# A change to a kernel

A Trainium2 kernel in Tile for eight cores. Each change is traced through the code before it is run; then its result is given, and at the end why.

## The reference

~~~python
import jax, jax.numpy as jnp
from jax import lax
import numpy as np
D_MODEL = 4096
BATCH = 1
SEQ = 256
DEPTH = 1
MEM_LEN = 256
HEAD_DIM = 128
DIL_GROUPS = ((128, 1), (512, 4), (2048, 16))
ATTN_WIDTH = 3 * D_MODEL // 8
CONV_WIDTH = 3 * D_MODEL // 8
XATTN_WIDTH = D_MODEL // 4
MIX_WIDTH = ATTN_WIDTH + CONV_WIDTH + XATTN_WIDTH
N_ATTN_HEADS = ATTN_WIDTH // HEAD_DIM
HEADS_PER_DIL = N_ATTN_HEADS // len(DIL_GROUPS)
N_XATTN_HEADS = 4
XATTN_HEAD_DIM = XATTN_WIDTH // N_XATTN_HEADS
CONV_K = 3
IN_COLS = 4 * ATTN_WIDTH + 4 * CONV_WIDTH + 2 * XATTN_WIDTH
BLOCK = 128
ROPE_THETA = 10000.0
EPS = 1e-6
NEG_INF = -1e30
kernel_name = "hybrid_dilated_conv_memory_layer"
def rms_norm(x, g):
    x32 = x.astype(jnp.float32)
    y = x32 * lax.rsqrt(jnp.mean(x32 * x32, axis=-1, keepdims=True) + EPS)
    return (y * g.astype(jnp.float32)).astype(x.dtype)
def rope(x, pos):
    half = x.shape[-1] // 2
    inv = 1.0 / (ROPE_THETA ** (jnp.arange(half, dtype=jnp.float32) / half))
    ang = pos.astype(jnp.float32)[:, None] * inv[None, :]
    cos = jnp.cos(ang)[:, None, :]
    sin = jnp.sin(ang)[:, None, :]
    x32 = x.astype(jnp.float32)
    x1, x2 = x32[..., :half], x32[..., half:]
    return jnp.concatenate([x1 * cos - x2 * sin, x2 * cos + x1 * sin], axis=-1).astype(x.dtype)
def dilated_window_attention(q, k, v, window, dilation):
    b, s, h, dh = q.shape
    steps = window // dilation
    L = s // dilation
    nb = -(-L // BLOCK)
    Lp = nb * BLOCK
    bd = b * dilation
    def to_sub(t):
        t = t.reshape(b, L, dilation, h, dh).transpose(0, 2, 1, 3, 4).reshape(bd, L, h, dh)
        return jnp.pad(t, ((0, 0), (0, Lp - L), (0, 0), (0, 0)))
    def band(t):
        tp = jnp.pad(t, ((0, 0), (BLOCK, 0), (0, 0), (0, 0))).reshape(bd, nb + 1, BLOCK, h, dh)
        return jnp.concatenate([tp[:, :-1], tp[:, 1:]], axis=2)
    qb = to_sub(q).reshape(bd, nb, BLOCK, h, dh)
    kb = band(to_sub(k))
    vb = band(to_sub(v))
    scores = jnp.einsum('znqhd,znkhd->znhqk', qb, kb,
                        preferred_element_type=jnp.float32) * (dh ** -0.5)
    qi = jnp.arange(BLOCK)[:, None]
    kk = jnp.arange(2 * BLOCK)[None, :]
    dist = qi + BLOCK - kk
    key_pos = (jnp.arange(nb)[:, None, None] - 1) * BLOCK + kk[None]
    valid = (dist >= 0) & (dist <= steps) & (key_pos >= 0)
    scores = jnp.where(valid[None, :, None], scores, NEG_INF)
    lse = jax.nn.logsumexp(scores, axis=-1)
    p = jnp.exp(scores - lse[..., None])
    out = jnp.einsum('znhqk,znkhd->znqhd', p.astype(v.dtype), vb)
    out = out.reshape(b, dilation, Lp, h, dh)[:, :, :L].transpose(0, 2, 1, 3, 4).reshape(b, s, h, dh)
    lse = lse.transpose(0, 1, 3, 2).reshape(b, dilation, Lp, h)[:, :, :L]
    lse = lse.transpose(0, 2, 1, 3).reshape(b, s, h)
    return out, lse
def short_conv(u, w):
    s = u.shape[1]
    up = jnp.pad(u, ((0, 0), (CONV_K - 1, 0), (0, 0)))
    y = up[:, 0:s] * w[0]
    for j in range(1, CONV_K):
        y = y + up[:, j:j + s] * w[j]
    return y
def memory_cross_attention(q, mk, mv):
    scores = jnp.einsum('bshd,bmhd->bhsm', q, mk,
                        preferred_element_type=jnp.float32) * (q.shape[-1] ** -0.5)
    p = jax.nn.softmax(scores, axis=-1)
    return jnp.einsum('bhsm,bmhd->bshd', p.astype(mv.dtype), mv)
def setup_float32(seed: int = 0) -> dict:
    key = jax.random.key(0)
    ks = jax.random.split(key, 10)
    f32 = jnp.float32
    x = jax.random.normal(ks[0], (BATCH, SEQ, D_MODEL), f32)
    mem = jax.random.normal(ks[1], (BATCH, MEM_LEN, D_MODEL), f32)
    pre_norm = 1.0 + 0.05 * jax.random.normal(ks[2], (DEPTH, D_MODEL), f32)
    w_in = jax.random.normal(ks[3], (DEPTH, D_MODEL, IN_COLS), f32) * D_MODEL ** -0.5
    conv_w = jax.random.normal(ks[4], (DEPTH, CONV_K, CONV_WIDTH), f32) * CONV_K ** -0.5
    mem_norm = 1.0 + 0.05 * jax.random.normal(ks[5], (DEPTH, D_MODEL), f32)
    w_mem_kv = jax.random.normal(ks[6], (DEPTH, D_MODEL, 2 * XATTN_WIDTH), f32) * D_MODEL ** -0.5
    w_out = jax.random.normal(ks[7], (DEPTH, MIX_WIDTH, D_MODEL), f32) * MIX_WIDTH ** -0.5
    post_norm = 1.0 + 0.05 * jax.random.normal(ks[8], (DEPTH, D_MODEL), f32)
    return {"x": x, "mem": mem, "pre_norm": pre_norm, "w_in": w_in, "conv_w": conv_w,
            "mem_norm": mem_norm, "w_mem_kv": w_mem_kv, "w_out": w_out,
            "post_norm": post_norm}
def reference_float32(x, mem, pre_norm, w_in, conv_w, mem_norm, w_mem_kv, w_out, post_norm):
    b, s, _ = x.shape
    m_len = mem.shape[1]
    pos = jnp.arange(s)
    mem_pos = jnp.arange(m_len)
    sizes = (ATTN_WIDTH,) * 4 + (CONV_WIDTH,) * 4 + (XATTN_WIDTH,) * 2
    split_pts = [int(c) for c in np.cumsum(sizes)[:-1]]
    for layer in range(DEPTH):
        h = rms_norm(x, pre_norm[layer])
        proj = h @ w_in[layer]
        q_a, k_a, v_a, z_a, u_c, b_c, c_c, z_c, q_x, z_x = jnp.split(proj, split_pts, axis=-1)
        q_a = rope(q_a.reshape(b, s, N_ATTN_HEADS, HEAD_DIM), pos)
        k_a = rope(k_a.reshape(b, s, N_ATTN_HEADS, HEAD_DIM), pos)
        v_a = v_a.reshape(b, s, N_ATTN_HEADS, HEAD_DIM)
        outs, lses = [], []
        for g, (window, dil) in enumerate(DIL_GROUPS):
            sl = slice(g * HEADS_PER_DIL, (g + 1) * HEADS_PER_DIL)
            o, l = dilated_window_attention(q_a[:, :, sl], k_a[:, :, sl], v_a[:, :, sl], window, dil)
            outs.append(o)
            lses.append(l)
        o = jnp.stack(outs, axis=2)
        alpha = jax.nn.softmax(jnp.stack(lses, axis=2), axis=2)
        y_attn = (o * alpha[..., None].astype(o.dtype)).reshape(b, s, ATTN_WIDTH)
        y_attn = y_attn * jax.nn.silu(z_a)
        y_conv = b_c * short_conv(c_c * u_c, conv_w[layer]) * jax.nn.silu(z_c)
        mkv = rms_norm(mem, mem_norm[layer]) @ w_mem_kv[layer]
        mk, mv = jnp.split(mkv, 2, axis=-1)
        mk = rope(mk.reshape(b, m_len, N_XATTN_HEADS, XATTN_HEAD_DIM), mem_pos)
        mv = mv.reshape(b, m_len, N_XATTN_HEADS, XATTN_HEAD_DIM)
        qx = rope(q_x.reshape(b, s, N_XATTN_HEADS, XATTN_HEAD_DIM), pos + m_len)
        y_x = memory_cross_attention(qx, mk, mv).reshape(b, s, XATTN_WIDTH) * jax.nn.silu(z_x)
        y = jnp.concatenate([y_attn, y_conv, y_x], axis=-1) @ w_out[layer]
        x = x + rms_norm(y, post_norm[layer])
    return x
_drawn_inputs = setup_float32
def setup_float32(seed=0):
    import zlib
    import numpy as np
    out = dict(_drawn_inputs(seed))
    spreads = {}
    factors = {'mem_norm': 8.0}
    for name, (base, spread) in spreads.items():
        noise = np.random.default_rng([zlib.crc32(name.encode()), seed]).standard_normal(out[name].shape)
        drawn = base * np.exp(spread * noise) if base else spread * noise
        out[name] = __import__('jax').numpy.asarray(drawn.astype(out[name].dtype))
    for name, factor in factors.items():
        out[name] = (out[name] * factor).astype(out[name].dtype)
    return out
def setup_inputs():
    return {k: jnp.asarray(v).astype(jnp.bfloat16) for k, v in setup_float32(0).items()}
def reference(**inputs):
    out = reference_float32(**{k: v.astype(jnp.float32) for k, v in inputs.items()})
    return jax.tree.map(lambda v: v.astype(jnp.bfloat16), out)
~~~

## The kernel

This version passes the check below. Parts that the changes do not touch are left out, as marked.

~~~python
from contextlib import ExitStack
import ml_dtypes
import numpy as np
import concourse.bass as bass
from concourse import mybir
from concourse.libnrt import (
    PhysicalAddress,
    get_dma_mask_from_physical,
    logical_to_physical_core_id,
)
BF = mybir.dt.bfloat16
F32 = mybir.dt.float32
F16 = mybir.dt.float16
ALU = mybir.AluOpType
ACTF = mybir.ActivationFunctionType
AX = mybir.AxisListType
POOL = mybir.EngineType.Pool
EPS = 1e-6
D = 4096
S = 256
DEPTH_A = 5
DEPTH_B = 4
DEPTH_C = 3
KT = 32
def input_shard_spec():
    chip = ("core_a", "core_b", "hbm")
    return {
        "w_out": (None, None, chip),
        "post_norm": (None, chip),
        "mem": (None, None, chip),
        "mem_norm": (None, chip),
        "w_mem_kv": (None, chip, None),
    }
def _rope_tables():
    def cs(half, pos):
        inv = 1.0 / (10000.0 ** (np.arange(half, dtype=np.float64) / half))
        ang = inv[:, None] * np.asarray(pos, np.float64)[None, :]
        return np.cos(ang), np.sin(ang)
# ... lines 39 to 52 left out
def _masks():
    out = np.zeros((2, 128, 3, S), np.float32)
    j = np.arange(S)[None, :]
    for h in range(2):
        i = np.arange(128)[:, None] + 128 * h
        for g, dil in enumerate((1, 4, 16)):
            d = i - j
            ok = (d >= 0) & (d % dil == 0) & (d // dil <= 128)
            out[h, :, g, :] = np.where(ok, 0.0, -1e30)
    return out.reshape(2, 128, 3 * S)
def _arm_targets(arm, n=4):
    node = arm.node_id_4
    r = arm.logical % 8
    chip = arm.logical - r
    got = {}
    for q in range(n):
        ph = logical_to_physical_core_id(chip + r - r % n + q, node, trn_type="TRN2")
        got[q] = (
            PhysicalAddress.from_phys(ph),
            get_dma_mask_from_physical(int(arm) % 128, ph),
        )
    return r, got
def _split_engines(masks, counts):
    taken, got = 0, []
    for mask, n in zip(masks, counts):
        free = [e for e in range(16) if mask >> e & 1 and not taken >> e & 1][:n]
        assert len(free) == n, (masks, counts)
        m = sum(1 << e for e in free)
        taken |= m
        got.append(m)
    return got
def kernel(tc, ins, outs):
    nc = tc.nc
# ... lines 86 to 89 left out
    w_out = ins["w_out"][0]
    conv_w = ins["conv_w"][0]
    pre = ins["pre_norm"]
    memn = ins["mem_norm"]
    post = ins["post_norm"]
    out = outs[0][0]
# ... lines 96 to 104 left out
    sel_np[1, :, 1] = 0.5
    sel_d = nc.inline_tensor(sel_np, name="sel_tab")
    def core_idx(eng):
        pid = eng.partition_id()
        return eng.snap(pid // 2), eng.snap(pid // 4), eng.snap(pid % 4), eng.snap(pid % 2)
    with ExitStack() as es:
        consts = es.enter_context(tc.sbuf_pool(name="consts", bufs=1))
        wpool = es.enter_context(tc.sbuf_pool(name="wts", bufs=10))
        big = es.enter_context(tc.sbuf_pool(name="big", bufs=1))
        work = es.enter_context(tc.sbuf_pool(name="work", bufs=2))
        one = es.enter_context(tc.sbuf_pool(name="one", bufs=1))
        psum = es.enter_context(tc.psum_pool(name="ps", bufs=6))
        psum_t = es.enter_context(tc.psum_pool(name="pst", bufs=2))
        can1 = one.tile([128, 2816], BF, name="can1")
        can2 = one.tile([128, 2, 2, 2, 128], BF, name="can2")
        yAall = one.tile([128, 8, 5, 128], BF, name="yAall")
        can3 = one.tile([128, 2, 258], BF, name="can3")
        can4 = one.tile([128, 258], BF, name="can4")
        yTall = one.tile([128, 8, 2, 128], BF, name="yTall")
        yHall = one.tile([128, 8, 128], BF, name="yHall")
        mall = big.tile([128, 8, 516], BF, name="mall", tag="f0")
        mmsg = big.tile([128, 8, 516], BF, name="mmsg", tag="f1")
        ces = ExitStack()
        cc = ces.enter_context(
            tc.collective(
                replica_groups=groups,
                shared_outs=[t[:] for t in (can1, can2, can3, can4, yAall, yTall, yHall, mall)],
                sems=8,
            )
        )
        gam = consts.tile([64, 128], BF, name="gam")
        nc.vector.memset(gam[:], 0.0)
        ident = consts.tile([128, 128], BF, name="ident")
        nc.scalar.dma_start(out=ident[:], in_=ident_d[:, :])
        nc.scalar.dma_start(out=gam[0:32, :], in_=pre[0].rearrange("(j p) -> j p", p=128))
        nc.scalar.dma_start(out=gam[32:36, :], in_=memn[0].rearrange("(j p) -> j p", p=128))
        j_s, s_s, m_s, h_s = core_idx(nc.sync)
        j_a, s_a, m_a, h_a = core_idx(nc.scalar)
        mhalf = consts.tile([128, 2], F32, name="mhalf")
        nc.gpsimd.memset(mhalf[:], -0.5)
        gcv = consts.tile([16, 128], BF, name="gcv")
        nc.vector.memset(gcv[:], 0.0)
        for t in range(3):
            nc.scalar.dma_start(
                out=gcv[5 * t : 5 * t + 3, :], in_=conv_w[:, bass.ds(j_a * 384 + t * 128, 128)]
            )
        sel = consts.tile([128, 2], F32, name="sel")
        nc.scalar.dma_start(
            out=sel[:], in_=sel_d[bass.ds(h_a, 1)].rearrange("o p s -> p (o s)")
        )
        xn = [big.tile([128, D], BF, name="xn%d" % t) for t in range(2)]
        mn = one.tile([128, 2, 512], BF, name="mn", tag="mn")
        loads = []
        def load(dst, src, depth):
            ins_ = nc.sync.dma_start(out=dst, in_=src)
            if len(loads) >= depth:
                tc.add_manual_dep(
                    ins_.ins, loads[-depth].ins.name,
                    mybir.DependencyInfo(mybir.DependencyClass.Sync, mybir.DependencyReason.DATA),
                    reason="bounded queue",
                )
            loads.append(ins_)
        m_v = mem.rearrange("(t p) d -> p t d", p=128)
        wa = w_in[:, 0:6144].rearrange("(kt p) (m g s c) -> p kt m g s c", p=128, m=4, g=3, s=2)
# ... lines 169 to 173 left out
        identf = consts.tile([128, 128], F32, name="identf")
        tab = consts.tile([128, 6, S], F32, name="rope")
        tab16 = consts.tile([128, 6, S], F16, name="rope16")
        mask = consts.tile([128, 3 * S], BF, name="mask")
        gpost = consts.tile([128, 512], BF, name="gpost")
        def load_x(c):
            for t in range(2):
                load(
                    xn[t][:, c * 512 : (c + 1) * 512],
                    x[t * 128 : (t + 1) * 128, c * 512 : (c + 1) * 512],
                    DEPTH_A,
                )
        load(mn[:], m_v, DEPTH_A)
        w2 = []
        for c in range(2):
            w = wpool.tile([128, 4, 1024], BF, name="w")
# ... lines 190 to 197 left out
        for c in range(8):
            w = wpool.tile([128, 4, 1024], BF, name="w")
            ks = slice(4 * c, 4 * c + 4)
            for g in range(3):
                load(
                    w[:, :, g * 256 : (g + 1) * 256],
                    wa[:, ks, bass.ds(m_s, 1), g, bass.ds(s_s, 1), :].rearrange(
                        "p k o i d -> p k (o i d)"
                    ), DEPTH_A)
                if g == (1 if c == 0 else 0) and c < 7:
                    load_x(c + 1)
            load(
                w[:, :, 768:1024],
                wx[
                    :, ks, bass.ds(mq_s, 1), bass.ds(s_s, 1), bass.ds(h_s, 1), :
                ].rearrange("p k o i b d -> p k (o i b d)"), DEPTH_A)
            w1.append(w)
            if c == 2:
                load(identf[:], identf_d[:, :], DEPTH_A)
                load(
                    tab16[:, 4:6],
                    rope_d[bass.ds(m_s, 1), 4:6].rearrange("o t p s -> p (o t) s"),
                    DEPTH_A,
                )
            if c == 5:
                load(
                    tab16[:, 0:4],
                    rope_d[bass.ds(m_s, 1), 0:4].rearrange("o t p s -> p (o t) s"),
                    DEPTH_A,
                )
        load(
            mask[:], mask_d[bass.ds(h_s, 1)].rearrange("o p s -> p (o s)"), DEPTH_A)
        w3 = []
        k0 = 0
        while k0 < KT:
            n = min(5, KT - k0)
            w = wpool.tile([128, n, 2, 384], BF, name="w")
            for ka, kb in ((0, 3), (3, 5)) if n > 3 else ((0, n),):
                for q in range(2):
                    load(
                        w[:, ka:kb, q, :],
                        wc[
                            :, k0 + ka : k0 + kb, bass.ds(2 * q + h_s, 1),
                            bass.ds(j_s * 384, 384),
                        ].rearrange("p k o c -> p k (o c)"),
                        DEPTH_B,
                    )
            w3.append(w)
            k0 += n
        load(gpost[:], post[0:1, :].partition_broadcast(128), DEPTH_B)
        w5 = []
        cv = w_out[1536:3072].rearrange("(j t p) c -> p j t c", t=3, p=128)
        rows = [
# ... lines 251 to 255 left out
        for pair in rows:
            w = wpool.tile([128, 8, 512], BF, name="w")
            for e in range(4):
                load(
                    w[:, 2 * e : 2 * e + 2],
                    pair[e // 2][:, 2 * (e % 2) : 2 * (e % 2) + 2, :],
                    DEPTH_C,
                )
            w5.append(w)
        nc.gpsimd.tensor_scalar(gpost[:], gpost[:], float(D) ** 0.5, None, op0=ALU.mult)
        wz = consts.tile([128, 256], BF, name="wz")
        nc.vector.memset(wz[:], 0.0)
        wps = psum_t.tile([128, 256], F32, name="tp")
        for n in range(14):
            nc.tensor.matmul(wps[:], lhsT=wz[:, 0:128], rhs=wz[:], start=True, stop=True)
        gps = psum_t.tile([128, 64], BF, name="tp")
        nc.tensor.transpose(gps[:], gam[:], ident[0:64, 0:64])
        gT = consts.tile([128, 64], F32, name="gT")
        nc.vector.tensor_copy(gT[:], gps[:])
        xT = big.tile([128, KT, S], BF, name="xT")
        def transpose_in(src, c0, dst, g, split=False):
            tp = psum_t.tile([128, 4, S], BF, name="tp")
            for k in range(4):
                for t in range(2):
                    col = c0 + k * 128
                    nc.tensor.transpose(
                        tp[:, k, t * 128 : (t + 1) * 128], src(t)[:, col : col + 128], ident[:]
                    )
            if split:
                for k in range(4):
                    nc.vector.tensor_scalar(
                        dst[:, k], tp[:, k], g[:, k : k + 1], None, op0=ALU.mult
                    )
                return
            nc.vector.tensor_tensor(
                out=dst, in0=tp[:], in1=g.unsqueeze(2).to_broadcast([128, 4, S]), op=ALU.mult
            )
        pe_order = ExitStack()
        pe_order.enter_context(tc.manual_schedule(engines={mybir.EngineType.PE, mybir.EngineType.Activation, mybir.EngineType.DVE}))
        def x_in(c):
            transpose_in(lambda t: xn[t], c * 512, xT[:, 4 * c : 4 * c + 4, :], gT[:, 4 * c : 4 * c + 4])
        def rstd(ss, nm):
            v = one.tile([128, 2], F32, name=nm + "v")
            nc.vector.tensor_scalar(v[:], ss[:], 1.0 / D, EPS, op0=ALU.mult, op1=ALU.add)
            nc.gpsimd.tensor_tensor(out=v[:], in0=v[:], in1=mhalf[:], op=ALU.pow)
            rb = one.tile([128, 2, 128], F32, name=nm + "rb", tag="rb")
            nc.vector.tensor_copy(rb[:], v[:].unsqueeze(2).to_broadcast([128, 2, 128]))
            return rb
        def on_all(rb, nm):
            bps = psum_t.tile([128, S], F32, name="tp")
            for t in range(2):
                nc.tensor.matmul(
                    bps[:, t * 128 : (t + 1) * 128], lhsT=rb[:, t], rhs=identf[:],
                    start=True, stop=True,
                )
            rbc = one.tile([128, S], F32, name=nm + "rbc")
            nc.vector.tensor_copy(rbc[:], bps[:])
            return rbc
        xsp = one.tile([128, 2, 8], F32, name="xsp")
        def x_sq(c):
            for t in range(2):
                junk = one.tile([128, 1024], BF, name="junk", tag="ctz")
                nc.scalar.activation(
                    junk[:, 0:512], xn[t][:, c * 512 : (c + 1) * 512], ACTF.Square,
                    accum_out=xsp[:, t, c : c + 1],
                )
        def th(ap):
            return ap.rearrange("p (t s) -> p t s", t=2)
        def rope_pair(a0, a1, cos, sin, outs_):
            for o, (p, q, op) in enumerate(((a0, a1, ALU.subtract), (a1, a0, ALU.add))):
                t1 = work.tile([128, 2, S], F32, name="t1")
                t2 = work.tile([128, 2, S], F32, name="t2")
                nc.vector.tensor_tensor(out=t1[:, 0], in0=p, in1=cos, op=ALU.mult)
                nc.vector.tensor_tensor(out=t2[:, 0], in0=q, in1=sin, op=ALU.mult)
                nc.vector.tensor_tensor(out=outs_[o], in0=th(t1[:, 0]), in1=th(t2[:, 0]), op=op)
        def group_exchange(dst_tile, moves, recv):
            for arm in tc.SwitchCoreId([POOL], n=256):
# ... lines 333 to 335 left out
                cc.remote_dma_fused(
                    [
                        bass.RemoteDMATransfer(
                            dma_engine_mask=m,
                            srcs=[s_],
                            dsts=[
                                bass.Dst(
                                    d_, rid=tgt[q][0].rid, pnc=tgt[q][0].pnc, write_sem=recv.sem
                                )
                            ],
                            alu_op=bass.HOSTGEN_ALU_COPY,
                        )
                        for (q, d_, s_, _), m in zip(lst, ms)
                    ]
                )
            cc.wait_inc(recv, 16, acquire=[dst_tile[:]])
        def f2(ap):
            return ap.rearrange("p a b -> p (a b)")
        def f3(ap):
            return ap.rearrange("p a b c -> p (a b c)")
        mT = one.tile([128, 4, S], BF, name="mT", tag="mR")
        transpose_in(lambda t: mn[:, t], 0, mT[:], gT[:, 32:36], True)
        for j in range(8):
            ps = psum.tile([128, 2, S], F32, name="acc")
            for k in range(4):
                for u in range(2):
                    col = (j % 4) * 256 + u * 128
                    nc.tensor.matmul(
                        ps[:, u, :], lhsT=w2[j // 4][:, k, col : col + 128], rhs=mT[:, k, :],
                        start=(k == 0 and u == 0), stop=(k == 3), skip_group_check=True,
                    )
            q, s_, b = j // 4, j // 2 % 2, j % 2
            dst = mmsg[:, 4 * s_ + 2 * (1 - q) + b, 0:512]
            if j % 2:
                nc.scalar.copy(dst, ps[:].rearrange("p u s -> p (u s)"))
            else:
                nc.vector.tensor_copy(dst, ps[:].rearrange("p u s -> p (u s)"))
            if j == 5:
                x_in(0)
        ms = one.tile([128, 2], F32, name="ms")
        for t in range(2):
            junk = one.tile([128, 1024], BF, name="junk", tag="ctz")
            nc.scalar.activation(
                junk[:, 0:512], mn[:, t, :], ACTF.Square, accum_out=ms[:, t : t + 1]
            )
        msb = ms[:].unsqueeze(1).to_broadcast([128, 8, 2])
        nc.vector.tensor_copy(mmsg[:, :, 512:514], msb)
        nc.vector.tensor_tensor(
            out=mmsg[:, :, 514:516], in0=msb, in1=mmsg[:, :, 512:514], op=ALU.subtract
        )
        inc = cc.remote_dma_broadcast_einops(
# ... lines 387 to 389 left out
        msum = one.tile([128, 2, S], F32, name="msum", tag="sc")
        mem_rows = {}
        def mem_sum(u):
            nc.vector.tensor_reduce(
                msum[:, u, :],
                mall[:, :, u * S : (u + 1) * S].rearrange("p r s -> p s r"),
                axis=AX.X,
                op=ALU.add,
            )
        def mem_rms():
            mss = one.tile([128, 2], F32, name="mss")
            nc.vector.tensor_reduce(
                mss[:],
                mall[:, :, 512:516].rearrange("p r (a t) -> p t r a", t=2),
                axis=AX.XY,
                op=ALU.add,
            )
            return rstd(mss, "m")
        def mem_tab(rb):
            rm = on_all(rb, "m")
            for q in range(4, 6):
                nc.gpsimd.tensor_tensor(out=tab[:, q, :], in0=tab16[:, q, :], in1=rm[:], op=ALU.mult)
        def mem_rope():
            mM = one.tile([128, 2, 2, 128], BF, name="mM", tag="mn")
            rope_pair(
                msum[:, 0, :], msum[:, 1, :], tab[:, 4, :], tab[:, 5, :],
                [mM[:, :, 0, :], mM[:, :, 1, :]],
            )
            def moves2(m):
                d_ = f3(can2[:, 1 - m // 2])
                return [(2 * (m % 2) + h, d_, f3(mM[:]), 8) for h in range(2)]
            group_exchange(can2, moves2, cc.sems[2])
        acc1 = [psum.tile([128, 2, S], F32, name="acc") for _ in range(4)]
        x_sq(0)
        for c in range(8):
# ... lines 425 to 436 left out
            if c == 6:
                xss = one.tile([128, 2], F32, name="xss")
                nc.vector.tensor_reduce(xss[:], xsp[:], axis=AX.X, op=ALU.add)
                rbx = rstd(xss, "x")
            if c == 7:
                rx = on_all(rbx, "x")
                for q in range(4):
                    nc.gpsimd.tensor_tensor(
                        out=tab[:, q, :], in0=tab16[:, q, :], in1=rx[:], op=ALU.mult
                    )
            steps = [(k, u) for k in range(4) for u in range(8)]
            if c in (0, 7):
                steps = [(k, 2 * v + e) for v in range(4) for k in range(4) for e in range(2)]
            for n_, (k, u) in enumerate(steps):
                if c == 0 and n_ == 8:
                    x_in(1)
                kk = 4 * c + k
                nc.tensor.matmul(
                    acc1[u // 2][:, u % 2, :],
                    lhsT=w1[c][:, k, u * 128 : (u + 1) * 128],
                    rhs=xT[:, kk, :],
                    start=(kk == 0 and u % 2 == 0),
                    stop=(kk == KT - 1),
                    skip_group_check=True,
                )
        mR = one.tile([128, 2, 2, 3, 128], BF, name="mR", tag="mR")
        mX = one.tile([128, 2, 2, 128], BF, name="mX")
        def acc(u):
            return acc1[u // 2][:, u % 2, :]
        for g in range(3):
            t1 = work.tile([128, 2, S], F32, name="t1")
            t2 = work.tile([128, 2, S], F32, name="t2")
            def tb(q, lo, hi):
                return tab[lo:hi, q, :].unsqueeze(1).to_broadcast([hi - lo, 2, S])
            nc.vector.tensor_tensor(out=t1[:], in0=acc1[g][:], in1=tb(0, 0, 128), op=ALU.mult)
            nc.vector.tensor_tensor(
                out=t2[0:64], in0=acc1[g][64:128], in1=tb(1, 0, 64), op=ALU.mult
            )
            nc.vector.tensor_tensor(
                out=t2[64:128], in0=acc1[g][0:64], in1=tb(1, 64, 128), op=ALU.mult
            )
            for a in range(2):
                nc.gpsimd.tensor_tensor(
                    out=mR[:, a, :, g, :], in0=th(t1[:, a]), in1=th(t2[:, a]), op=ALU.add
                )
        rope_pair(
            acc(6), acc(7), tab[:, 2, :], tab[:, 3, :], [mX[:, :, 0, :], mX[:, :, 1, :]]
        )
        cQ, cK, cV = can1[:, 0:384], can1[:, 384:1152], can1[:, 1152:1920]
        cZ, cQX, cZX = can1[:, 1920:2304], can1[:, 2304:2560], can1[:, 2560:2816]
        def moves1(m):
            lst = []
            for q in range(4):
                a, h = divmod(q, 2)
                if m in (1, 2):
                    lst.append((q, cK if m == 1 else cV, f3(mR[:, a]), 3))
                else:
                    lst.append((q, cQ if m == 0 else cZ, f2(mR[:, a, h]), 3))
            for h in range(2):
                lst.append((2 * (m % 2) + h, cQX if m < 2 else cZX, f2(mX[:, h]), 2))
            return lst
        group_exchange(can1, moves1, cc.sems[1])
        yA = one.tile([128, 5, 128], BF, name="yA")
        def softmax(sc_ap, n, scale, nm):
            nmx = one.tile([128, 1], F32, name=nm + "nmx")
            nc.vector.tensor_reduce(nmx[:], sc_ap, axis=AX.X, op=ALU.max, negate=True)
            if scale != 1.0:
                nc.vector.tensor_scalar(nmx[:], nmx[:], scale, None, op0=ALU.mult)
            p = one.tile([128, n], BF, name=nm + "p")
            ssum = one.tile([128, 1], F32, name=nm + "sum")
            nc.scalar.activation(
                p[:], sc_ap, ACTF.Exp, bias=nmx[:], scale=scale, accum_out=ssum[:]
            )
            rs = one.tile([128, 1], F32, name=nm + "rs")
            nc.vector.reciprocal(rs[:], ssum[:])
            dg = one.tile([128, 128], BF, name=nm + "dg")
            nc.vector.tensor_scalar(dg[:], ident[:], rs[:], None, op0=ALU.mult)
            return p, dg
        att = {}
        def self_scores():
# ... lines 517 to 519 left out
            sc = one.tile([128, 3, S], F32, name="sc", tag="sc")
            sps0 = psum.tile([128, 2, S], F32, name="acc")
            sps1 = psum.tile([128, 2, S], F32, name="acc")
# ... lines 523 to 536 left out
            vps = psum_t.tile([128, 6, 128], BF, name="tp")
# ... lines 538 to 540 left out
            vt = one.tile([128, 6, 128], BF, name="vt")
            nc.vector.tensor_copy(vt[:], vps[:])
            att.update(p=p, dg=dg, vt=vt)
        def self_probs():
            p, dg = att["p"], att["dg"]
            pT = one.tile([128, 6, 128], BF, name="pT")
            for half in range(2):
                pps = psum.tile([128, 3, 128], F32, name="acc")
# ... lines 549 to 555 left out
            zz = one.tile([128, 5, 128], F32, name="zz")
# ... lines 557 to 567 left out
        def self_out():
            vt, pT, zz = att["vt"], att["pT"], att["zz"]
            ops = psum.tile([128, 3, 128], F32, name="acc")
# ... lines 571 to 580 left out
        def mem_scores():
# ... lines 582 to 584 left out
            xps = psum.tile([128, S], F32, name="acc")
# ... lines 586 to 592 left out
            mvps = psum_t.tile([128, 4, 128], BF, name="tp")
# ... lines 594 to 596 left out
            mvt = one.tile([128, 4, 128], BF, name="mvt")
            nc.vector.tensor_copy(mvt[:], mvps[:])
            att.update(px=px, dgx=dgx, mvt=mvt)
        def mem_probs():
            px, dgx = att["px"], att["dgx"]
            pxps = psum.tile([128, 2, 128], F32, name="acc")
            for t in range(2):
                nc.tensor.matmul(
                    pxps[:, t, :], lhsT=px[:, t * 128 : (t + 1) * 128], rhs=dgx[:],
                    start=True, stop=True, skip_group_check=True,
                )
            pxT = one.tile([128, 2, 128], BF, name="pxT")
            nc.scalar.copy(pxT[:], pxps[:])
            att.update(pxT=pxT)
        def mem_out():
            mvt, pxT, zz = att["mvt"], att["pxT"], att["zz"]
            oxps = psum.tile([128, 2, 128], F32, name="acc")
# ... lines 614 to 627 left out
        def conv_half(a0, a1, n, nm):
            rb_ = rx[:].unsqueeze(1).to_broadcast([128, n, S])
            bz = one.tile([128, n, S], F32, name="cbz")
            nc.vector.tensor_tensor(out=bz[:], in0=a1, in1=rb_, op=ALU.mult)
            tz = one.tile([128, n, S], F32, name="ctz", tag="ctz")
# ... lines 633 to 638 left out
            pr = one.tile([128, n, 2 + S], BF, name=nm + "pr")
            nc.vector.memset(pr[:, :, 0:2], 0.0)
            nc.vector.tensor_tensor(out=pr[:, :, 2 : 2 + S], in0=a0, in1=bz[:], op=ALU.mult)
            return pr
        def conv_moves(pr, dst, n):
            def moves(m):
                h = m % 2
# ... lines 646 to 658 left out
        def conv_y(src, ts, y):
            for src_, t, y_ in zip(src, ts, y):
                cwt = gcT[:, 5 * t : 5 * t + 3]
                tmp = work.tile([128, 128], F32, name="ccv")
                nc.vector.tensor_scalar(tmp[:], src_[:, 0:128], cwt[:, 0:1], None, op0=ALU.mult)
                for j in (1, 2):
                    nc.vector.scalar_tensor_tensor(
                        out=tmp[:], in0=src_[:, j : j + 128], scalar=cwt[:, j : j + 1], in1=tmp[:],
                        op0=ALU.mult, op1=ALU.add,
                    )
                nc.vector.tensor_tensor(out=y_, in0=tmp[:], in1=src_[:, 130:258], op=ALU.mult)
        gps = psum_t.tile([128, 16], BF, name="tp")
        nc.tensor.transpose(gps[:], gcv[:], ident[0:16, 0:16])
        gcT = consts.tile([128, 16], F32, name="gcT")
        nc.vector.tensor_copy(gcT[:], gps[:])
        acc3 = [psum.tile([128, 2, S], F32, name="acc") for _ in range(2)]
        hooks = {21: self_scores, 24: mem_scores, 28: self_probs, 31: mem_probs}
        for kk in range(KT):
            if kk in hooks:
                hooks[kk]()
            for q in range(2):
                for t in range(2):
                    nc.tensor.matmul(
                        acc3[q][:, t, :],
                        lhsT=w3[kk // 5][:, kk % 5, q, t * 128 : (t + 1) * 128],
                        rhs=xT[:, kk, :],
                        start=(kk == 0 and t == 0),
                        stop=(kk == KT - 1),
                        skip_group_check=True,
                    )
        dT = [can3[:, t] for t in range(2)]
        def conv_T_half():
            prT = conv_half(acc3[0][:], acc3[1][:], 2, "T")
            group_exchange(can3, conv_moves(prT, dT, 2), cc.sems[4])
        def conv_T_out():
            yT = one.tile([128, 2, 128], BF, name="yT")
            conv_y(dT, (0, 1), [yT[:, t] for t in range(2)])
            inc = cc.remote_dma_broadcast_einops(
                yTall[:], yT[:], remote_sem=cc.sems[5], repeat="R p t s -> S p R t s"
            )
            cc.wait_inc(cc.sems[5], inc, acquire=[yTall[:]])
        acc4 = psum.tile([128, 2, S], F32, name="acc")
        hooks = {2: self_out, 4: mem_out, 5: conv_T_half}
        for kk in range(KT):
            if kk in hooks:
                hooks[kk]()
            for q in range(2):
                nc.tensor.matmul(
                    acc4[:, q, :],
                    lhsT=w3[kk // 5][:, kk % 5, q, 256:384],
                    rhs=xT[:, kk, :],
                    start=(kk == 0 and q == 0),
                    stop=(kk == KT - 1),
                    skip_group_check=True,
                )
        prH = conv_half(acc4[:, 0:1, :], acc4[:, 1:2, :], 1, "H")
        group_exchange(can4, conv_moves(prH, [can4[:]], 1), cc.sems[7])
        def conv_H_out():
            yH = one.tile([128, 128], BF, name="yH")
            conv_y([can4[:]], (2,), [yH[:]])
            inc = cc.remote_dma_broadcast_einops(
                yHall[:], yH[:], remote_sem=cc.sems[6], repeat="R p s -> S p R s"
            )
            cc.wait_inc(cc.sems[6], inc, acquire=[yHall[:]])
        conv_T_out()
        conv_H_out()
        po = [psum.tile([128, 512], F32, name="acc") for _ in range(2)]
        def project(t, lo_, hi_):
            order = []
            for kt in range(12):
                order.append((kt // 8, kt % 8, yAall[:, 2 * (kt % 4) + t, kt // 4, :]))
            for kt in range(8):
                order.append(
                    (1 + kt // 4, (4 + kt) % 8, yAall[:, 2 * (kt // 2) + t, 3 + kt % 2, :])
                )
            for u in range(2):
                for j in range(4):
                    order.append((2 + u, 4 * (1 - u) + j, yTall[:, 2 * j + t, u, :]))
            for j in range(4):
                order.append((3, 4 + j, yHall[:, 2 * j + t, :]))
            for n in range(lo_, hi_):
                c, k, lhsT = order[n]
                nc.tensor.matmul(
                    po[t][:], lhsT=lhsT, rhs=w5[c][:, k, :], start=(n == 0), stop=(n == 31)
                )
        project(0, 0, 20)
        project(1, 0, 16)
        project(0, 20, 28)
        ces.close()
        fin = [big.tile([128, 8, 516], BF, name="fin%d" % t, tag="f%d" % t) for t in range(2)]
        ces = ExitStack()
        cc = ces.enter_context(
            tc.collective(replica_groups=groups, shared_outs=[f[:] for f in fin], sems=2)
        )
        def gather(t):
            msg = work.tile([128, 514], BF, name="msg")
            sqj = one.tile([128, 1024], BF, name="junk", tag="ctz")
            pss = work.tile([128, 1], F32, name="pss")
            nc.scalar.activation(sqj[:, 0:512], po[t][:], ACTF.Square, accum_out=pss[:])
            nc.vector.tensor_tensor(out=msg[:, 0:512], in0=po[t][:], in1=gpost[:], op=ALU.mult)
            nc.vector.tensor_copy(msg[:, 512:513], pss[:])
            nc.vector.scalar_tensor_tensor(
                out=msg[:, 513:514], in0=pss[:], scalar=D * EPS / 8, in1=msg[:, 512:513],
                op0=ALU.add, op1=ALU.subtract,
            )
            recv = cc.sems[t]
            for arm in tc.SwitchCoreId([POOL], n=256):
                r, tgt = _arm_targets(arm, 8)
                def send(q, slots, n):
                    pa, mask = tgt[q]
                    ms = _split_engines([mask] * len(slots), [n] * len(slots))
                    cc.remote_dma_fused(
                        [
                            bass.RemoteDMATransfer(
                                dma_engine_mask=m,
                                srcs=[msg[:]],
                                dsts=[
                                    bass.Dst(
                                        fin[t][:, slot, 0:514], rid=pa.rid, pnc=pa.pnc,
                                        write_sem=recv.sem,
                                    )
                                ],
                                alu_op=bass.HOSTGEN_ALU_COPY,
                            )
                            for slot, m in zip(slots, ms)
                        ]
                    )
                send(0, [r], 8)
                if r:
                    for e in range(4):
                        send(r, [2 * e, 2 * e + 1], 8)
            cc.wait_inc(recv, 64, acquire=[fin[t][:]])
        def scale_of(t):
            parts = fin[t][:, :, 512:514]
            v = work.tile([128, 1], F32, name="fv")
            nc.vector.tensor_reduce(v[:], parts, axis=AX.XY, op=ALU.add)
            nc.gpsimd.tensor_tensor(out=v[:], in0=v[:], in1=mhalf[:, 0:1], op=ALU.pow)
            return v
        def store(t, r0, n, ot):
            nc.sync.dma_start(
                out=out[t * 128 : (t + 1) * 128, r0 * 512 : (r0 + n) * 512],
                in_=ot[:, 0:n].rearrange("p r c -> p (r c)"),
            )
        def finish(t, v, r0, n):
            ot = wpool.tile([128, 4, 512], BF, name="w")
            nc.vector.scalar_tensor_tensor(
                out=ot[:, 0:n],
                in0=fin[t][:, r0 : r0 + n, 0:512],
                scalar=v[:],
                in1=xn[t][:, r0 * 512 : (r0 + n) * 512].rearrange("p (r c) -> p r c", r=n),
                op0=ALU.mult,
                op1=ALU.add,
            )
            store(t, r0, n, ot)
        def finish_pe(t, v, r0, n):
            dv = one.tile([128, 128], BF, name="dv")
            nc.vector.tensor_scalar(dv[:], ident[:], v[:], None, op0=ALU.mult)
            ot = wpool.tile([128, 4, 512], BF, name="w")
            for r in range(r0, r0 + n):
                ps = psum.tile([128, 512], F32, name="acc")
                nc.tensor.matmul(
                    ps[:], lhsT=ident[:], rhs=xn[t][:, r * 512 : (r + 1) * 512],
                    start=True, stop=False,
                )
                nc.tensor.matmul(
                    ps[:], lhsT=dv[:], rhs=fin[t][:, r, 0:512], start=False, stop=True
                )
                nc.scalar.copy(ot[:, r - r0], ps[:])
                if (r - r0) % 2:
                    nc.sync.dma_start(
                        out=out[t * 128 : (t + 1) * 128, (r - 1) * 512 : (r + 1) * 512],
                        in_=ot[:, r - r0 - 1 : r - r0 + 1].rearrange("p r c -> p (r c)"),
                    )
        project(0, 28, 32)
        gather(0)
        project(1, 16, 32)
        gather(1)
        for t in range(2):
            v = scale_of(t)
            finish_pe(t, v, 4, 4)
            finish(t, v, 0, 2)
            finish(t, v, 2, 2)
# ... lines 841 to 843 left out
~~~

## The check

Each version is built for the chip and then run in the instruction-level simulator with its race detector on. The run must end, and the outputs must be finite and agree with the reference within bounds. A version can fail by a data race, a semaphore race, a deadlock, NaN or inf, wrong values, a read of memory that it has not written, or a refusal by the build. The simulator fills memory that was never written with NaN and refuses most reads of bytes that still belong to an earlier tile. Tile gives a tile its slot at its first write; tiles of one tag take their slots in the order in which the code first writes them, while other ready work may be reordered; a deadlock over slots is found when the kernel is built. The race detector takes semaphore waits and drains, with what follows from them, as order. Queue order serves between TensorE's matmuls and transposes, except in the row-tile case below; on another engine it does not order a compute instruction's write after an earlier compute instruction's read, whatever the distance. It also counts as data races, when nothing orders them, two engines on one PSUM bank and 32-partition quadrant, reads included; two matmuls from different row tiles of one tiling mode into one bank and quadrant; and two Pool instructions in which different Q7 cores both read or both write the same 16 partitions, the cores being counted from each operand's start partition. A wait on an engine's compute instruction covers its earlier compute instructions. Most reads of SBUF or PSUM bytes last written under another tensor's name are refused, padding included.

## Change 1, to the kernel above

~~~diff
--- before.py
+++ after.py
@@ -132,32 +132,34 @@
                 sems=8,
             )
         )
-        gam = consts.tile([64, 128], BF, name="gam")
-        nc.vector.memset(gam[:], 0.0)
+        gam = consts.tile([32, 128], BF, name="gam")
+        gmm = consts.tile([4, 128], BF, name="gmm")
         ident = consts.tile([128, 128], BF, name="ident")
+        nc.scalar.dma_start(out=gmm[:], in_=memn[0].rearrange("(j p) -> j p", p=128))
         nc.scalar.dma_start(out=ident[:], in_=ident_d[:, :])
-        nc.scalar.dma_start(out=gam[0:32, :], in_=pre[0].rearrange("(j p) -> j p", p=128))
-        nc.scalar.dma_start(out=gam[32:36, :], in_=memn[0].rearrange("(j p) -> j p", p=128))
+        nc.scalar.dma_start(out=gam[:], in_=pre[0].rearrange("(j p) -> j p", p=128))
+        eps = consts.tile([128, 1], F32, name="eps")
+        nc.gpsimd.memset(eps[:], EPS)
         j_s, s_s, m_s, h_s = core_idx(nc.sync)
-        j_a, s_a, m_a, h_a = core_idx(nc.scalar)
+        j_p, s_p, m_p, h_p = core_idx(nc.gpsimd)
         mhalf = consts.tile([128, 2], F32, name="mhalf")
         nc.gpsimd.memset(mhalf[:], -0.5)
         gcv = consts.tile([16, 128], BF, name="gcv")
         nc.vector.memset(gcv[:], 0.0)
         for t in range(3):
-            nc.scalar.dma_start(
-                out=gcv[5 * t : 5 * t + 3, :], in_=conv_w[:, bass.ds(j_a * 384 + t * 128, 128)]
+            nc.gpsimd.dma_start(
+                out=gcv[5 * t : 5 * t + 3, :], in_=conv_w[:, bass.ds(j_p * 384 + t * 128, 128)]
             )
         sel = consts.tile([128, 2], F32, name="sel")
-        nc.scalar.dma_start(
-            out=sel[:], in_=sel_d[bass.ds(h_a, 1)].rearrange("o p s -> p (o s)")
+        nc.gpsimd.dma_start(
+            out=sel[:], in_=sel_d[bass.ds(h_p, 1)].rearrange("o p s -> p (o s)")
         )
         xn = [big.tile([128, D], BF, name="xn%d" % t) for t in range(2)]
         mn = one.tile([128, 2, 512], BF, name="mn", tag="mn")
         loads = []
         def load(dst, src, depth):
             ins_ = nc.sync.dma_start(out=dst, in_=src)
-            if len(loads) >= depth:
+            if len(loads) >= 10:
                 tc.add_manual_dep(
                     ins_.ins, loads[-depth].ins.name,
                     mybir.DependencyInfo(mybir.DependencyClass.Sync, mybir.DependencyReason.DATA),
@@ -262,16 +264,18 @@
                     DEPTH_C,
                 )
             w5.append(w)
-        nc.gpsimd.tensor_scalar(gpost[:], gpost[:], float(D) ** 0.5, None, op0=ALU.mult)
         wz = consts.tile([128, 256], BF, name="wz")
         nc.vector.memset(wz[:], 0.0)
         wps = psum_t.tile([128, 256], F32, name="tp")
-        for n in range(14):
+        for n in range(17):
             nc.tensor.matmul(wps[:], lhsT=wz[:, 0:128], rhs=wz[:], start=True, stop=True)
-        gps = psum_t.tile([128, 64], BF, name="tp")
-        nc.tensor.transpose(gps[:], gam[:], ident[0:64, 0:64])
-        gT = consts.tile([128, 64], F32, name="gT")
-        nc.vector.tensor_copy(gT[:], gps[:])
+        def per_partition(src, n, nm):
+            ps = psum_t.tile([128, n], BF, name="tp")
+            nc.tensor.transpose(ps[:], src[:], ident[0:n, 0:n])
+            dst = consts.tile([128, n], F32, name=nm)
+            nc.vector.tensor_copy(dst[:], ps[:])
+            return dst
+        gmT = per_partition(gmm, 4, "gmT")
         xT = big.tile([128, KT, S], BF, name="xT")
         def transpose_in(src, c0, dst, g, split=False):
             tp = psum_t.tile([128, 4, S], BF, name="tp")
@@ -354,7 +358,10 @@
         def f3(ap):
             return ap.rearrange("p a b c -> p (a b c)")
         mT = one.tile([128, 4, S], BF, name="mT", tag="mR")
-        transpose_in(lambda t: mn[:, t], 0, mT[:], gT[:, 32:36], True)
+        transpose_in(lambda t: mn[:, t], 0, mT[:], gmT[:], True)
+        for n in range(3):
+            nc.tensor.matmul(wps[:], lhsT=wz[:, 0:128], rhs=wz[:], start=True, stop=True)
+        gT = per_partition(gam, 32, "gT")
         for j in range(8):
             ps = psum.tile([128, 2, S], F32, name="acc")
             for k in range(4):
@@ -459,6 +466,9 @@
                     stop=(kk == KT - 1),
                     skip_group_check=True,
                 )
+        fin = [big.tile([128, 8, 516], BF, name="fin%d" % t, tag="f%d" % t) for t in range(2)]
+        for f in fin:
+            nc.gpsimd.memset(f[:].bitcast(mybir.dt.uint32), 0)
         mR = one.tile([128, 2, 2, 3, 128], BF, name="mR", tag="mR")
         mX = one.tile([128, 2, 2, 128], BF, name="mX")
         def acc(u):
@@ -722,8 +732,9 @@
             cc.wait_inc(cc.sems[6], inc, acquire=[yHall[:]])
         conv_T_out()
         conv_H_out()
-        po = [psum.tile([128, 512], F32, name="acc") for _ in range(2)]
-        def project(t, lo_, hi_):
+        PARTS = ((0, 384), (384, 512))
+        po = [[psum.tile([128, b - a], F32, name="acc") for a, b in PARTS] for _ in range(2)]
+        def project(t, lo_, hi_, parts=(0, 1)):
             order = []
             for kt in range(12):
                 order.append((kt // 8, kt % 8, yAall[:, 2 * (kt % 4) + t, kt // 4, :]))
@@ -738,43 +749,44 @@
                 order.append((3, 4 + j, yHall[:, 2 * j + t, :]))
             for n in range(lo_, hi_):
                 c, k, lhsT = order[n]
-                nc.tensor.matmul(
-                    po[t][:], lhsT=lhsT, rhs=w5[c][:, k, :], start=(n == 0), stop=(n == 31)
-                )
+                for i in parts:
+                    nc.tensor.matmul(
+                        po[t][i][:], lhsT=lhsT, rhs=w5[c][:, k, slice(*PARTS[i])],
+                        start=(n == 0), stop=(n == 31),
+                    )
         project(0, 0, 20)
         project(1, 0, 16)
         project(0, 20, 28)
         ces.close()
-        fin = [big.tile([128, 8, 516], BF, name="fin%d" % t, tag="f%d" % t) for t in range(2)]
         ces = ExitStack()
         cc = ces.enter_context(
             tc.collective(replica_groups=groups, shared_outs=[f[:] for f in fin], sems=2)
         )
         def gather(t):
-            msg = work.tile([128, 514], BF, name="msg")
+            msg = work.tile([128, 516], BF, name="msg")
             sqj = one.tile([128, 1024], BF, name="junk", tag="ctz")
-            pss = work.tile([128, 1], F32, name="pss")
-            nc.scalar.activation(sqj[:, 0:512], po[t][:], ACTF.Square, accum_out=pss[:])
-            nc.vector.tensor_tensor(out=msg[:, 0:512], in0=po[t][:], in1=gpost[:], op=ALU.mult)
-            nc.vector.tensor_copy(msg[:, 512:513], pss[:])
-            nc.vector.scalar_tensor_tensor(
-                out=msg[:, 513:514], in0=pss[:], scalar=D * EPS / 8, in1=msg[:, 512:513],
-                op0=ALU.add, op1=ALU.subtract,
-            )
+            for i, (a, b) in enumerate(PARTS):
+                nc.scalar.activation(
+                    sqj[:, a:b], po[t][i][:], ACTF.Square,
+                    accum_out=msg[:, 512 + 2 * i : 514 + 2 * i].bitcast(F32),
+                )
+                nc.vector.tensor_tensor(
+                    out=msg[:, a:b], in0=po[t][i][:], in1=gpost[:, a:b], op=ALU.mult
+                )
             recv = cc.sems[t]
             for arm in tc.SwitchCoreId([POOL], n=256):
                 r, tgt = _arm_targets(arm, 8)
-                def send(q, slots, n):
+                def send(q, slots, n, width):
                     pa, mask = tgt[q]
                     ms = _split_engines([mask] * len(slots), [n] * len(slots))
                     cc.remote_dma_fused(
                         [
                             bass.RemoteDMATransfer(
                                 dma_engine_mask=m,
-                                srcs=[msg[:]],
+                                srcs=[msg[:, 0:width].bitcast(mybir.dt.uint32)],
                                 dsts=[
                                     bass.Dst(
-                                        fin[t][:, slot, 0:514], rid=pa.rid, pnc=pa.pnc,
+                                        fin[t][:, slot, 0:width].bitcast(mybir.dt.uint32), rid=pa.rid, pnc=pa.pnc,
                                         write_sem=recv.sem,
                                     )
                                 ],
@@ -783,16 +795,17 @@
                             for slot, m in zip(slots, ms)
                         ]
                     )
-                send(0, [r], 8)
+                send(0, [r], 8, 516)
                 if r:
                     for e in range(4):
-                        send(r, [2 * e, 2 * e + 1], 8)
+                        send(r, [2 * e, 2 * e + 1], 8, 4)
             cc.wait_inc(recv, 64, acquire=[fin[t][:]])
         def scale_of(t):
-            parts = fin[t][:, :, 512:514]
+            parts = fin[t][:, :, 512:516].bitcast(F32)
             v = work.tile([128, 1], F32, name="fv")
             nc.vector.tensor_reduce(v[:], parts, axis=AX.XY, op=ALU.add)
-            nc.gpsimd.tensor_tensor(out=v[:], in0=v[:], in1=mhalf[:, 0:1], op=ALU.pow)
+            nc.scalar.activation(v[:], v[:], ACTF.Sqrt, scale=1.0 / D, bias=eps[:])
+            nc.vector.reciprocal(v[:], v[:])
             return v
         def store(t, r0, n, ot):
             nc.sync.dma_start(
@@ -831,7 +844,8 @@
                     )
         project(0, 28, 32)
         gather(0)
-        project(1, 16, 32)
+        project(1, 16, 32, (0,))
+        project(1, 16, 32, (1,))
         gather(1)
         for t in range(2):
             v = scale_of(t)
~~~

### Trace

1. The diff, in order.
 - `gam` shrinks to [32,128], and a new `gmm` [4,128] takes `memn`. A new `eps` [128,1] F32 is added. The `gcv` and `sel` loads move to the Pool queue with `j_p`, `h_p`.
 - `load` starts its bound at 10 entries instead of `depth`.
 - The `gpost` prescale is removed.
 - Warm-up matmuls on `wps` become 17, with 3 more after the `mT` transposes. `per_partition` builds `gmT` and `gT` through tag `tp` (2 slots).
 - `fin` (tags `f0`, `f1`) is allocated after the `acc1` loop and memset on Pool as uint32.
 - `po` becomes four tiles of tag `acc` (6 slots), split 384 and 128 columns.
 - `msg` is 516 wide with two fp32 sums. The sends carry uint32 views of 516 or 4 columns.
 - `scale_of` uses Sqrt and reciprocal. The last `project(1, ...)` runs once per part.

2. Gammas. `memn[0]` was loaded into 4 rows of 128 and `pre[0]` into 32 rows, so `gmm[:]` and `gam[:]` are filled completely and the dropped memset leaves no unwritten row. `per_partition(gmm, 4, "gmT")` transposes [4,128] with `ident[0:4,0:4]` into a BF [128,4]. The Trainium skill says a 2-byte transpose writes pairs into whole words; 4 and 32 are even unit-step counts starting at the tile's base, so every element lands at its own address. `gmT[:]` supplies columns 0 to 3 for `g[:, k:k+1]`. `gT` has columns 0 to 31; `x_in(7)` reads `gT[:, 28:32]`, the last four. `x_in(0)` runs at `j == 5`, after `gT` is written.

3. Do the `tp` slots form a cycle? `wps` takes slot A. `gmm`'s `ps` takes B, and its DVE copy into `gmT` frees B. `transpose_in` needs a third tile while `wps` is still to be written by three later matmuls in fixed PE order. B comes free without them, since the slot pool hands out any free slot, so `tp` enters B. The three matmuls then write A and end `wps`. The `ps` of `gam` takes A after them, or B after the four `tensor_scalar` reads. None of these waits on a later PE instruction. `wps` is never read. If `gam`'s transpose follows the full-array matmuls in A, both start at row 0, so they are not two different row tiles of one mode.

4. Moved loads. `gcv` is memset on DVE and then written in rows 0:3, 5:8 and 10:13 by Pool DMAs, a tracked write after write. Source and destination are BF, with no cast. `core_idx(nc.gpsimd)` snaps its own registers for the queue that uses them. The printed uses of `j_a` and `h_a` are all replaced; uses in left-out lines cannot be seen.

5. `load` bound. Entry 11 has `len(loads) == 10` and indexes `loads[-5]`; every depth is 5, 4 or 3, so the index exists and points to an earlier DMA. The first ten merely run free. Data dependences are tracked separately.

6. `fin` early. Can `fin[0]` get `f0` before `ces.close()`? `mall` holds `f0`. Its printed readers are `mem_sum` and `mem_rms`, whose calls are not printed (lines 425 to 436 are left out, inside the `acc1` loop). `mmsg` holds `f1` and is read by the broadcast. Release of a tile waits for all its accessors, the broadcast included, so the Pool memset waits for the outgoing read. Pool is not among the manually scheduled engines, so other ready Pool work need not queue behind the memset. Remote writes into `mall` are finished once the broadcast's wait, which precedes the reads, is met.

7. Can a peer write `fin` before this core's memset? Peers write only after the second `tc.collective(... shared_outs=[f[:] for f in fin] ...)` is entered, which names `fin` and comes after the memset in the code. This entry already had to follow the release of `mall` and `mmsg` from the same bytes, so it is ordered against accesses to its tiles; the memset is now one of these. The two memsets both start at partition 0 on different tiles, so each Q7 core stays in its own partitions.

8. Bytes read in `fin`. Core 0 receives slots 0 to 7, one from each `r`, 516 columns each: full coverage. Core r ≠ 0 sends itself slots 0 to 7 with 4 columns each. Columns 4 to 515 then hold the memset's zeros, written under the name `fin`. There the sum is 0, so Sqrt gives sqrt(EPS) = 1e-3 and the reciprocal gives 1000: finite. These cores held only their own message in every slot before the change as well, so the full gathered result belongs to core 0.

9. Semaphore counts. `wait_inc(recv, 64)`: core 0 gets 8 senders times 8 engines = 64; core r gets 4 calls times 2 slots times 8 = 64. Widths do not enter. Source and destination views agree: 516 columns are 258 words, 4 columns are 2 words.

10. Message. `accum_out=msg[:, 512 + 2 * i : 514 + 2 * i].bitcast(F32)` covers byte offsets 1024 and 1028, both multiples of 4, and each is one fp32. The two sums fill 512:516, and the DVE multiplies fill 0:384 and 384:512, so all 516 columns are written before the send. The send is a uint32 copy, so fp32 halves are not taken as bf16 values. `fin[t][:, :, 512:516].bitcast(F32)` has row pitch 258 words and start 256 words: [128,8,2], sixteen partial sums, reduced in fp32.

11. Arithmetic. Before: (sum + D·EPS)^-0.5 with `gpost` times sqrt(D). Now: 1/sqrt(sum/D + EPS) with plain `gpost`; these are equal. `eps` is [128,1] F32 in SBUF, a legal ScalarE bias, memset near the start. The Sqrt and reciprocal work in place on `v`, across DVE, ACT and DVE, with tracked dependences. The Trainium skill measures Sqrt at 58 ULP at most on [1,2), far below bf16 rounding. `mhalf` is still used by `rstd`.

12. PSUM. Four `po` tiles occupy four of six `acc` slots; `acc4` frees after `conv_half`. Each tile has its own bank, so `start=(n == 0)` in part 1 does not clear part 0's bits. `project(1, 16, 32, (0,))` and `(1,)` each continue terms 0 to 15 to 31. In `gather`, ACT and DVE both read one bank; Tile serializes same-bank accesses of two engines within a tensor. `finish_pe` can use the two other slots, then those freed by `gather`.

13. Space. Additions are `gmm`, `eps` and `gmT`, a few hundred bytes, while `gT` halves and `pss` goes. The total cannot be formed from the printed lines.

14. Weighing. No fault survives. The riskiest new access is the Pool memset of `fin[1]` over the bytes of `mmsg`, a source for remote DMA, before the first collective closes. The release of `mmsg`, which depends on all its accessors, closes it; the entry of the second collective closes the peer-write side. A smaller risk lies in left-out lines around `mall`. The forecast is that the version passes.

Verdict before the run: it passes the check (chance of passing: 77 in 100).

### Result

The version passed the check.

## Why change 1 passed

A near version produced NaN or inf:

~~~text
concourse.bass_interp.WorkerFailure: Worker process crashed during simulation: 1 (exit code 1), 2 (exit code 1), 4 (exit code 1), 6 (exit code 1)
Worker 1 raised bass_rust.NonfiniteError: msg_2334 has 1 nan elements, 0.0015140503875968993%
(The other workers' errors are in this exception's `raised`, and on stderr.)
~~~

From that version to this one:

~~~diff
--- before.py
+++ after.py
@@ -467,4 +467,7 @@
                     skip_group_check=True,
                 )
+        fin = [big.tile([128, 8, 516], BF, name="fin%d" % t, tag="f%d" % t) for t in range(2)]
+        for f in fin:
+            nc.gpsimd.memset(f[:].bitcast(mybir.dt.uint32), 0)
         mR = one.tile([128, 2, 2, 3, 128], BF, name="mR", tag="mR")
         mX = one.tile([128, 2, 2, 128], BF, name="mX")
@@ -756,5 +759,4 @@
         project(0, 20, 28)
         ces.close()
-        fin = [big.tile([128, 8, 516], BF, name="fin%d" % t, tag="f%d" % t) for t in range(2)]
         ces = ExitStack()
         cc = ces.enter_context(
@@ -782,8 +784,8 @@
                             bass.RemoteDMATransfer(
                                 dma_engine_mask=m,
-                                srcs=[msg[:, 0:width]],
+                                srcs=[msg[:, 0:width].bitcast(mybir.dt.uint32)],
                                 dsts=[
                                     bass.Dst(
-                                        fin[t][:, slot, 0:width], rid=pa.rid, pnc=pa.pnc,
+                                        fin[t][:, slot, 0:width].bitcast(mybir.dt.uint32), rid=pa.rid, pnc=pa.pnc,
                                         write_sem=recv.sem,
                                     )
~~~

The easiest place to break is the packed message. `accum_out=msg[:, 512 + 2 * i : 514 + 2 * i].bitcast(F32)` puts two fp32 sums into four bf16 columns of `msg`. The low 16 bits of such a sum are arbitrary, so read as bf16 some are NaN patterns.

The near version sent `srcs=[msg[:, 0:width]]`, a bf16 view. Its run reports `msg_2334 has 1 nan elements, 0.0015140503875968993%`. One element in 128 × 516 = 66048 gives exactly that share, so the whole `msg` tile was checked as bf16. The message does not give its column. Columns 0 to 511 and the sums themselves feed core 0's output, which was finite in the run that passed, and the high half of a finite fp32 is never a bf16 NaN, so the element is the low half of a sum.

This version sends `msg[:, 0:width].bitcast(mybir.dt.uint32)` into a matching `fin` view, and `scale_of` reads `fin[t][:, :, 512:516].bitcast(F32)`. No printed line reads those halves as bf16. The rule, inferred from the element count in the message and from the pass of the uint32 view, is that the simulator's finiteness check takes an operand at its access dtype.

The near version also lacked the memset of `fin`, while cores other than 0 receive only columns 0 to 3 of each slot. The shown error comes at `msg`, before that could matter; the missing memset alone is not run.

On a chip. No chip run of this version is shown, and a pass in the simulator leaves that open.

The trace in hindsight. The forecast was right. Step 10 decided it: the uint32 send means that "fp32 halves are not taken as bf16 values", and the near run shows the failure when they are. Step 8 closed the other changed part, the zeros in columns 4 to 515 of each slot. Step 14 ranked the `fin` memset as the riskiest access, although the packed sums broke the near version. Step 6 rested on unseen lines around `mall`, and step 7 on how entry to the second collective is ordered; the pass settles both for the simulator only. The recounts hold: 64 increments on core 0 and on each other core, 258 and 2 words, sixteen partial sums.

To carry over. When fp32 values are packed into a bf16 tile that is then sent whole, check that every transfer and read takes those bytes at a width that is not bf16, because half of an fp32 can be a bf16 NaN pattern.
